# A change to a kernel

A Trainium2 kernel in raw Bass. Each change is traced through the code before it is run; then its result is given, and at the end why.

## The inputs

From the reference program:

~~~python
D_MODEL = 1024
BATCH = 1
SEQ = 1024
DEPTH = 2
CHUNK = 64
N_EVEN = (DEPTH + 1) // 2
N_ODD = DEPTH // 2
A_HEADS = 8
A_KV_HEADS = 2
A_HEAD_DIM = 64
A_WINDOW = 128
A_WIN_CHUNKS = A_WINDOW // CHUNK
ROPE_THETA = 10000.0
B_HEADS = 4
B_HEAD_DIM = 128
B_CONV = 4
NORM_EPS = 1e-6
C_WIDTH = D_MODEL
C_HEADS = 4
C_BLOCK = C_WIDTH // C_HEADS
C_CONV = 4
C_EXP = 8.0
N_GROUPS = 4
EXPERTS_PER_GROUP = 8
N_EXPERTS = N_GROUPS * EXPERTS_PER_GROUP
TOP_K_INNER = 2
D_EXPERT = 512
MOE_BLOCK = 128
DN_ALPHA = (2.0 * DEPTH) ** 0.25
DN_BETA = (8.0 * DEPTH) ** -0.25
LN_EPS = 1e-5
A_Q = A_HEADS * A_HEAD_DIM
A_KV = A_KV_HEADS * A_HEAD_DIM
B_W = B_HEADS * B_HEAD_DIM
HYB_IN = A_Q + 2 * A_KV + 4 * B_W + 2 * B_HEADS
HYB_MIX = A_Q + B_W
HYB_SPLITS = [A_Q, A_Q + A_KV, A_Q + 2 * A_KV, A_Q + 2 * A_KV + 3 * B_W,
              A_Q + 2 * A_KV + 4 * B_W, A_Q + 2 * A_KV + 4 * B_W + B_HEADS]
kernel_name = "hybrid_swa_deltanet_rglru_hmoe"
F32 = jnp.float32
~~~

The reference program's inputs, by name, type and shape:

~~~text
x: float32 [1, 1024, 1024]
positions: int32 [1, 1024]
hyb_w_in: float32 [1, 1024, 2824]
hyb_sinks: float32 [1, 8]
hyb_conv_w: float32 [1, 4, 1536]
hyb_a_log: float32 [1, 4]
hyb_dt_bias: float32 [1, 4]
hyb_norm_g: float32 [1, 128]
hyb_w_out: float32 [1, 1024, 1024]
rec_w_in: float32 [1, 1024, 2048]
rec_conv_w: float32 [1, 4, 1024]
rec_conv_b: float32 [1, 1024]
rec_w_a: float32 [1, 4, 256, 256]
rec_b_a: float32 [1, 1024]
rec_w_x: float32 [1, 4, 256, 256]
rec_b_x: float32 [1, 1024]
rec_lambda: float32 [1, 1024]
rec_w_out: float32 [1, 1024, 1024]
moe_rg_w: float32 [2, 1024, 4]
moe_rg_b: float32 [2, 4]
moe_re_w: float32 [2, 1024, 32]
moe_re_b: float32 [2, 32]
moe_w_gate: float32 [2, 32, 1024, 512]
moe_w_up: float32 [2, 32, 1024, 512]
moe_w_down: float32 [2, 32, 512, 1024]
ln_g: float32 [2, 2, 1024]
ln_b: float32 [2, 2, 1024]
~~~

## The kernel

This version passes the check below. Parts that the changes do not touch are left out, as marked.

~~~python
from contextlib import ExitStack
import numpy as np
import concourse.bass as bass
from concourse import mybir
from concourse.alu_op_type import AluOpType as ALU
ACT = mybir.ActivationFunctionType
F32 = mybir.dt.float32
F32R = mybir.dt.float32r
I32 = mybir.dt.int32
BF16 = mybir.dt.bfloat16
AX = mybir.AxisListType.X
P = 128
SEQ = 1024
D = 1024
NT = SEQ // P
KC = D // P
HALF = 512
A_HEADS, A_KV, A_HD = 8, 2, 64
B_HEADS = 4
CONV = 4
# ... lines 21 to 26 left out
F = 512
FC = F // P
OVERFLOW = 18
TABLE = EXPERTS + OVERFLOW + 2
BLOCKS = EXPERTS + 2 * OVERFLOW + 2
STATIC, LIGHT = 4, 14
L = P // 2
NOBODY = 1 << 20
PIECE = 2048
RAW, EARLY, IN_H, SPLIT = 12, 3, 4, 6
ORDER = [("z", 0), ("z", 1), ("r", 0), ("q", 0), ("r", 1), ("q", 1), ("r", 2), ("q", 2), ("r", 3), ("r", 4), ("q", 3),
         ("k", 0), ("k", 1), ("k", 2), ("k", 3), ("v", 0), ("v", 1), ("v", 2), ("v", 3), ("z", 2), ("z", 3)]
N_CH = len(ORDER)
KIND = [kind for kind, _ in ORDER]
LAST_ROTARY = max(n for n in range(N_CH) if KIND[n] == "r")
def ahead(n, kinds):
    return sum(kind in kinds for kind in KIND[:n])
# ... lines 44 to 78 left out
    def __init__(self, eng, sem, base=0):
        self.eng, self.sem, self.base, self.n = eng, sem, base, 0
# ... lines 81 to 84 left out
def program(nc, a, out):
    ctx = ExitStack()
    with ctx:
        def sb(name, shape, dt=F32, scope=ctx):
            return scope.enter_context(nc.sbuf_tensor(name, shape, dt))
        def sb_both(name, shape, scope=ctx):
            with ExitStack() as passing:
                plain = sb(name, shape, scope=passing)
            return plain, sb(name + "_r", shape, F32R, scope=scope)
        stage_sems = []
        def sem(name):
            stage_sems.append(nc.alloc_semaphore(name))
            return stage_sems[-1]
# ... lines 98 to 101 left out
        h_dram = nc.dram_tensor("h_rows", (SEQ, D), F32, kind="Internal").ap()
        y_dram = nc.dram_tensor("expert_rows", (2 * SEQ, D), F32, kind="Internal").ap()
        ps = ctx.enter_context(nc.psum_tensor("ps", [P, 8, HALF], F32))
        h, h_r = sb_both("h", [P, NT, D])
        with ExitStack() as passing:
            hT_b = sb("hT_b", [P, KC, 2 * SEQ], BF16, scope=passing)
        hT, hT_r = sb_both("hT", [P, KC, SEQ])
# ... lines 109 to 114 left out
        m = Machine(nc, a, sb, sb_both, sem, ps, h, h_r, hT, hT_r, hT_b, cst, rows, gates, src_idx, dst_idx, ctl, h_dram, y_dram)
        at_end = (nc.sbuf_usable_end - 4 * KC * SEQ) // 64 * 64
        w_first = nc.alloc_sbuf_tensor_at("w_out_first", [P, KC, D], F32, offset=at_end)
        w_first_r = nc.alloc_sbuf_tensor_at("w_out_first_r", [P, KC, D], F32R, offset=at_end)
        hybrid(m, w_first)
# ... lines 120 to 139 stand in the diff
    def __init__(self, nc, a, sb, sb_both, sem, ps, h, h_r, hT, hT_r, hT_b, cst, rows, gates, src_idx, dst_idx, ctl, h_dram, y_dram):
        self.nc, self.a, self.sb, self.sem = nc, a, sb, sem
        self.sb_both, self.h_r, self.hT_r, self.hT_b = sb_both, h_r, hT_r, hT_b
        self.ps, self.h, self.hT, self.cst, self.rows = ps, h, hT, cst, rows
# ... lines 144 to 158 left out
def hybrid(m, w_out):
    nc, a, sb, sem = m.nc, m.a, m.sb, m.sem
# ... lines 161 to 163 left out
    scope = ExitStack()
    with scope:
        z = sb("z", [P, B_HEADS, SEQ], scope=scope)
        bkq, bkq_r = m.sb_both("bkq", [P, 2, B_HEADS, SEQ], scope=scope)
        vb, vb_r = m.sb_both("vb", [P, NT, B_HEADS, P], scope=scope)
# ... lines 169 to 175 left out
        place = (nc.sbuf_usable_end - 3 * 4 * B_HEADS * P) // 64 * 64
        joins = Joins(m, nc.alloc_sbuf_tensor_at("joins", [P, 2, 3, B_HEADS, P // 2], F32, offset=place), bkq, t_dram, s_inv)
# ... lines 178 to 185 left out
        delta_net(m, z, bkq, vb, kbg, kg, attnT, beta, glast, joins, w_out)
def project(m, qT, kT, v_tok, z, bkq, bkq_r, vb, vb_r, beta, g_raw):
    nc, a, sb, sem, ps, hT = m.nc, m.a, m.sb, m.sem, m.ps, m.hT
    scope = ExitStack()
    with scope:
        w_vs = sb("w_vs", [P, KC, P + 8], scope=scope)
        work = sb("work", [P, 4, SEQ], scope=scope)
        w_ch, w_lo = m.sb_both("w_ch", [P, 2, KC, P], scope=scope)
# ... lines 194 to 200 left out
        LATER = LAST_ROTARY + 4
        w_hi = lambda n: (w_hi_first if n < LATER else w_hi_later)[:, n % 2]
        cos, sin, pos = m.h[:, 0, :], m.h[:, 1, :], m.h[:, 2, :].bitcast(I32)
        raw = sb("raw", [P, 2, CONV - 1 + SEQ], scope=scope)
# ... lines 205 to 218 left out
        s_w = [sem(f"w_ch_in{j}") for j in range(2)]
# ... lines 220 to 222 left out
        x_taken, x_split, w_taken, w_split = (sem(x) for x in ("x_taken", "x_split", "w_taken", "w_split"))
        ang, trig, soft_in, soft_out, zero = sem("angle"), sem("trig"), sem("soft_in"), sem("soft_out"), sem("padded")
        PI = float(np.float32(3.1415925))
        with nc.Block() as block:
            @block.sync
            def _(sp):
                sp.dma_start(w_vs[:], a["w_vs"]).then_inc(s_wv, 16)
                for q in range(4):
                    cols = slice(2 * q * P, 2 * (q + 1) * P)
                    if q == 0:
                        sp.dma_start(hT[:, 0:KC // 2, cols], a["xT"][:, 0:KC // 2, cols]).then_inc(s_x_first, 16)
                    some = slice(0 if q else KC // 2, KC)
                    if q == 3:
                        sp.dma_start(w_ch[:, 0], a["w_ch"][0]).then_inc(s_w[0], 16)
                    sp.dma_start(hT[:, some, cols], a["xT"][:, some, cols]).then_inc(s_x[q], 16)
                sp.dma_start(w_ch[:, 1], a["w_ch"][1]).then_inc(s_w[1], 16)
# ... lines 239 to 242 left out
                def turn_halves(n):
# ... lines 244 to 246 left out
                    for b in range(4):
                        to, of = SUB * b, SUB * (b ^ 1)
                        sp.dma_start(sq[to:to + SUB, n % 2, :], raw[of:of + SUB, n % 2, CONV - 1:]).then_inc(s_rot[n % 2], 16)
# ... lines 250 to 255 left out
                for n in range(2, N_CH):
                    sp.wait_ge(proj, NT + n - 1)
                    sp.dma_start(w_ch[:, n % 2], a["w_ch"][n]).then_inc(s_w[n % 2], 16)
# ... lines 259 to 263 left out
            def _(pe):
# ... lines 265 to 276 left out
                def main(n):
                    pe.wait_ge(w_split, n + 1)
                    pe.wait_ge(evac, NT if n < 2 else NT + n - 1)
                    for c, u in ([(c, u) for c in range(KC) for u in range(2)] if n else
                                 [(c, u) for u in range(2) for c in range(KC)]):
                        cols = slice(u * HALF, (u + 1) * HALF)
                        if n == 0 and c == 0:
                            pe.wait_ge(x_split, 4 * u + 4)
                        mm = three(pe, ps[:, 2 * (n % 2) + u, :], (w_hi(n)[:, c, :], w_lo[:, n % 2, c, :]),
                                   (x_hi[c][:, cols], x_lo[:, c, cols]), c == 0, c == KC - 1)
# ... lines 287 to 308 left out
            def _(act):
                steps = Steps(act, s_act)
                def take_w(n):
                    act.wait_ge(s_w[n % 2], 16 * (n // 2 + 1))
                    if n >= LATER:
                        act.wait_ge(fin, finished(LAST_ROTARY + 1))
                    act.activation(w_hi(n), w_ch[:, n % 2], ACT.Copy).then_inc(w_taken, 1)
                for t in range(NT):
                    if t % 2 == 0:
                        q = t // 2
                        cols = slice(2 * q * P, 2 * (q + 1) * P)
# ... lines 320 to 322 left out
                        for chunks, high in x_hi_parts:
                            act.activation(high[:, :, cols], hT[:, chunks, cols], ACT.Copy).then_inc(x_taken, 1)
# ... lines 325 to 327 left out
                    steps.link(act.activation(v_tok[:, t, :], ps[:, t % 4, 0:P], ACT.Copy))
                    act.activation(small[:, t, :], ps[:, t % 4, P:P + 8], ACT.Copy).then_inc(evac, 1)
# ... lines 330 to 348 left out
                for n in range(N_CH):
# ... lines 350 to 354 left out
                    else:
# ... lines 356 to 359 left out
                        act.activation(raw[:, n % 2, CONV - 1:].rearrange("p (u f) -> p u f", u=2), out, ACT.Copy).then_inc(evac, 1)
# ... lines 361 to 378 left out
            def _(v):
                steps = Steps(v, s_dve)
                steps.link(v.memset(eps[:], NORM_EPS))
                v.memset(raw[:, :, 0:CONV - 1], 0.0).then_inc(zero, 1)
                def split_w(n):
                    v.wait_ge(w_taken, n + 1)
                    take_low(v, w_lo[:, n % 2], w_ch[:, n % 2], w_hi(n)).then_inc(w_split, 1)
                for q in range(4):
                    cols = slice(2 * q * P, 2 * (q + 1) * P)
                    v.wait_ge(proj, 2 * q + 2)
                    for k, (chunks, high) in enumerate(x_hi_parts):
                        v.wait_ge(x_taken, 2 * q + k + 1)
                        take_low(v, x_lo[:, chunks, cols], hT[:, chunks, cols], high[:, :, cols]).then_inc(x_split, 1)
# ... lines 392 to 482 left out
def delta_keys(m, block, scope, v_tok, v_back, s_v, bkq, kbg, kg, attnT, beta, g_raw, Gc, glast, at_dram, bt_dram, s_sys, joins, inverse):
    nc, sb, sem, ps = m.nc, m.sb, m.sem, m.ps
# ... lines 485 to 532 left out
    def _(act):
        act.wait_ge(b_turned, 1)
        act.activation(bT[:], ps[0:NT * H, 7, 0:P], ACT.Copy).then_inc(bt_out, 1)
        act.wait_ge(gc_out, 1)
        act.activation(bg[:], Gc[:], ACT.Exp).then_inc(bg_exp, 1)
        for t in range(NT):
# ... lines 539 to 550 left out
            act.activation(ends[:, j], g[:, :, P - 1], ACT.Copy).then_inc(gexp, 1)
# ... lines 552 to 595 left out
    def _(sp):
# ... lines 597 to 602 left out
        for t in range(NT):
            sp.wait_ge(at_out, t + 1)
            for b in range(P // SUB):
                rows = slice(SUB * b, SUB * (b + 1))
                cols = slice(t * P + SUB * b, t * P + SUB * (b + 1))
                sp.dma_start(at_dram[:, t, b].rearrange("h j i -> j h i"), bkq[rows, 0, :, cols]).then_inc(s_sys, 16)
    return KeysDone((gexp, keys_out, attn_out), qg_out, expg)
def keys_and_attention(m, qT, kT, v_tok, bkq, kbg, kg, attnT, beta, g_raw, Gc, glast, at_dram, bt_dram, s_sys, joins, inverse):
    nc, sb, sem, ps, hT = m.nc, m.sb, m.sem, m.ps, m.hT
    scope = ExitStack()
    C = P // 2
    with scope:
# ... lines 615 to 620 left out
        s_dve, s_v, before = sem("att_dve"), sem("att_v_back"), sem("att_v_zero")
        sunk, shared, spread, share_out = (sem(f"att_{x}") for x in ("sunk", "shared", "spread", "share_out"))
        sink, below = m.rows[:, R_SINK:R_SINK + 8], mx[:, 0, 4, :]
        raw = lambda t: ps[:, 2 * (t % 2):2 * (t % 2) + 2, :].rearrange("p b (h w) -> p (b h) w", w=P)
        with nc.Block() as block:
# ... lines 626 to 746 left out
            def _(act):
# ... lines 748 to 759 left out
                def copy_p(t):
# ... lines 761 to 763 left out
                    act.activation(pT[:, t % 2].rearrange("p h w -> p (h w)"), ps[:, 4:6, :].rearrange("p b f -> p (b f)"),
                                   ACT.Copy).then_inc(p_out, 1)
                def copy_share(t):
# ... lines 767 to 771 left out
                    act.activation(share[:, t % 2, :], ps[:, 7, :], ACT.Copy).then_inc(share_out, 1)
# ... lines 773 to 778 left out
SUB = 32
class Inverse:
    def __init__(self, m, scope, at_dram, bt_dram, t_dram, s_sys, s_inv):
        sb, sem = m.sb, m.sem
# ... lines 783 to 810 left out
    def eliminate(self, v, steps, j):
        rows, cols = SUB - 1 - j, j + 1
# ... lines 813 to 831 left out
class Joins:
# ... lines 833 to 838 left out
    def load_blocks(self, sp, t):
        j = t % 2
        for b in range(P // SUB):
            rows, cols = slice(SUB * b, SUB * (b + 1)), slice(SUB * (b % 2), SUB * (b % 2 + 1))
            sp.dma_start(self.both[rows, j, :, cols], self.t_dram[:, :, t, b].rearrange("k h i c -> i (k h) c")).then_inc(self.s_t[j], 16)
# ... lines 844 to 849 left out
def delta_net(m, z, bkq, vb, kbg, kg, attnT, beta, glast, joins, w_out):
    nc, sb, sem, ps, hT = m.nc, m.sb, m.sem, m.ps, m.hT
    scope = ExitStack()
    H = B_HEADS
    PAIRS = NT // 2
    with scope:
# ... lines 856 to 876 left out
        s_norm, s_out_w = sem("dn_norm_g_in"), sem("dn_w_out_in")
# ... lines 878 to 886 left out
        with nc.Block() as block:
            @block.sync
            def _(sp):
                sp.dma_start(norm_g[:], m.a["norm_g"]).then_inc(s_norm, 16)
                sp.dma_start(w_out[:, 0:KC // 2, :], m.a["w_out"][0][:, 0:KC // 2, :]).then_inc(s_out_w, 16)
# ... lines 892 to 895 left out
                sp.wait_ge(s_out_w, 16)
# ... lines 897 to 985 left out
            def _(v):
# ... lines 987 to 1025 left out
                def gate(t):
# ... lines 1027 to 1029 left out
                for p in range(PAIRS + 1):
# ... lines 1031 to 1037 left out
                    if p >= 2:
                        for t in stages(p - 1)[1]:
                            gate(t)
# ... lines 1041 to 1052 left out
                for t in stages(PAIRS)[1]:
                    gate(t)
            @block.scalar
            def _(act):
                act.wait_ge(zeroed, 1)
                act.wait_ge(s_norm, 16)
                def copy_uw(t):
# ... lines 1060 to 1063 left out
                    act.activation(wT[:, j], bank(XB(t)), ACT.Copy)
                    act.activation(u[:, j], bank(TB(t)), ACT.Copy).then_inc(uw_out, 1)
# ... lines 1066 to 1075 left out
                def copy_y(t):
                    act.wait_ge(y_turned, t + 1)
                    act.activation(hT[:, 4:8, span(t)], bank(YB), ACT.Copy, scale=norm_g[:, 0:1]).then_inc(y_done, 1)
                for p in range(PAIRS + 1):
                    join, use = stages(p)
                    for t in use:
                        rms(t)
                    for t in join:
# ... lines 1084 to 1090 stand in the diff
        w_ch, w_lo = w_first
        w_hi = sb("rw_hi", [P, 2, KC, P], F32R, scope=scope)
        x_hi = sb("rx_hi", [P, KC, SEQ], F32R, scope=scope)
        x_lo = m.hT_r
        r, i, root, den = (m.h[:, 2 * k:2 * k + 2, :] for k in range(4))
        w_ax, ax_lo = m.sb_both("w_ax", [P, 2, 4, 2, 2 * P], scope=scope)
        vec = sb("rec_vec", [P, 8, KC], scope=scope)
        rate = sb("rate", [P, 6, KC], scope=scope)
        xr, xr_r = m.sb_both("xr", [P, KC, SEQ], scope=scope)
        ln, ln_r = m.sb_both("rec_ln", [P, 2, D], scope=scope)
        ax_hi = ln_r[:].rearrange("p s (x k w) -> p s x k w", x=2, k=2)
        branch = [[gate_r[:, k, :] for k in range(1, 5)], [gate_r[:, k, :] for k in range(4, KC)],
                  [xr_r[:, 0, :], xr_r[:, 1, :], gate_r[:, 6, :], gate_r[:, 7, :]], [xr_r[:, k, :] for k in range(4)]]
        raw = gate[:, 5:KC, :].rearrange("p c s -> p (c s)")[:, 0:2 * (CONV - 1 + SEQ)].rearrange("p (j s) -> p j s", j=2)
        s_vec, s_ax, s_w = sem("vec_in"), sem("ax_in"), [sem(f"rw_in{j}") for j in range(2)]
        proj, evac, conv, zero = sem("r_proj"), sem("r_evac"), sem("r_conv"), sem("r_zero")
        s_dve, ax_mm, ax_out, decays, scanned = sem("r_dve"), sem("ax_mm"), sem("ax_out"), sem("r_decays"), sem("scanned")
        x_taken, x_split, w_taken, w_split = (sem(x) for x in ("rx_taken", "rx_split", "rw_taken", "rw_split"))
        lam_in, lam_exp, rate_out, rooted, prepared = (sem(x) for x in ("lam_in", "lam_exp", "rate_out", "rooted", "prepared"))
# ... lines 1110 to 1115 stand in the diff
            @block.gpsimd
            def _(pool):
                for c in range(KC):
                    pool.wait_ge(ax_out, 2 * c + 2)
                    pool.tensor_tensor(i[:, c % 2, :], i[:, c % 2, :], xr[:, c, :], ALU.mult).then_inc(driven, 1)
            @block.sync
            def _(sp):
                sp.dma_start(vec[:], a["rec_vec"]).then_inc(s_vec, 16)
                for n in range(2, N):
                    sp.wait_ge(proj, n - 1)
                    sp.dma_start(w_ch[:, n % 2], a["rec_w_ch"][n]).then_inc(s_w[n % 2], 16)
                    if n == 2:
# ... lines 1128 to 1137 stand in the diff
                    j = n % 2
                    pe.wait_ge(w_split, n + 1)
                    if n >= 2:
                        pe.wait_ge(evac, n - 1)
                    for c in range(KC):
                        if n == 0:
                            pe.wait_ge(x_split, c + 1)
                        for hf in range(2):
                            cols = slice(hf * HALF, (hf + 1) * HALF)
                            mm = three(pe, ps[:, 2 * j + hf, :], (w_hi[:, j, c, :], w_lo[:, j, c, :]),
                                       (x_hi[:, c, cols], x_lo[:, c, cols]), c == 0, c == KC - 1)
                    mm.then_inc(proj, 1)
                def gates_of(c):
# ... lines 1151 to 1153 left out
                    for x in range(2):
                        if c:
                            pe.wait_ge(ax_out, 2 * c + x - 1)
                        for kt in range(2):
                            for hf in range(2):
                                cols = slice(hf * HALF, (hf + 1) * HALF)
                                mm = three(pe, ps[:, 4 + 2 * x + hf, :], (ax_hi[:, hd % 2, x, kt, out], ax_lo[:, x, hd, kt, out]),
                                           (branch[hd][kt][:, cols], branch[hd][2 + kt][:, cols]), kt == 0, kt == 1)
                        mm.then_inc(ax_mm, 1)
                idle(m, pe, 7, 2)
# ... lines 1164 to 1169 left out
            def _(act):
                def take_w(n):
                    if n >= 2:
                        act.wait_ge(s_w[n % 2], 16 * (n // 2))
                    act.activation(w_hi[:, n % 2], w_ch[:, n % 2], ACT.Copy).then_inc(w_taken, 1)
                def take_branch(hd):
                    act.wait_ge(conv, 2 * hd + 2)
                    if hd:
                        act.wait_ge(ax_mm, 4 * hd)
                    if hd == 1:
                        act.wait_ge(conv, KC)
                    if hd == 2:
                        act.wait_ge(driven, 2)
                        act.wait_ge(ax_split, 3)
                    for kt in range(2):
                        act.activation(branch[hd][kt], xr[:, 2 * hd + kt, :], ACT.Copy).then_inc(ax_taken, 1)
# ... lines 1186 to 1188 left out
                    act.activation(ax_hi[:, hd % 2], w_ax[:, :, hd], ACT.Copy).then_inc(ax_taken, 1)
                take_w(0)
                for c in range(KC):
                    act.activation(x_hi[:, c, :], hT[:, c, :], ACT.Copy).then_inc(x_taken, 1)
# ... lines 1193 to 1196 left out
                for n in range(KC):
# ... lines 1198 to 1200 left out
                    act.activation(raw[:, n % 2, CONV - 1:].rearrange("p (u f) -> p u f", u=2),
                                   ps[:, 2 * (n % 2):2 * (n % 2) + 2, :], ACT.Copy).then_inc(evac, 1)
# ... lines 1203 to 1207 left out
                for c in range(KC):
                    n, j = KC + c, c % 2
                    for x, dst in enumerate((r, i)):
                        act.wait_ge(ax_mm, 2 * c + x + 1)
# ... lines 1212 to 1225 left out
                    act.activation(gate[:, c, :].rearrange("p (u f) -> p u f", u=2), ps[:, 2 * j:2 * j + 2, :],
# ... lines 1227 to 1230 left out
            def _(v):
                steps = Steps(v, s_dve)
                v.memset(raw[:, :, 0:CONV - 1], 0.0).then_inc(zero, 1)
                def split_w(n):
                    v.wait_ge(w_taken, n + 1)
                    take_low(v, w_lo[:, n % 2], w_ch[:, n % 2], w_hi[:, n % 2]).then_inc(w_split, 1)
                def split_branch(hd):
                    if hd:
                        v.wait_ge(ax_mm, 4 * hd)
                    if hd == 3:
                        v.wait_ge(driven, 4)
                    for kt in range(2):
                        v.wait_ge(ax_taken, 3 * hd + kt + 1)
                        take_low(v, branch[hd][2 + kt], xr[:, 2 * hd + kt, :], branch[hd][kt]).then_inc(ax_split, 1)
                    v.wait_ge(ax_taken, 3 * hd + 3)
                    take_low(v, ax_lo[:, :, hd], w_ax[:, :, hd], ax_hi[:, hd % 2]).then_inc(ax_split, 1)
                split_w(0)
                for c in range(KC):
                    v.wait_ge(x_taken, c + 1)
                    take_low(v, x_lo[:, c, :], hT[:, c, :], x_hi[:, c, :]).then_inc(x_split, 1)
# ... lines 1251 to 1260 left out
                for n in range(KC):
                    v.wait_ge(evac, n + 1)
                    dst = xr[:, n, :]
                    steps.link(v.tensor_scalar(dst, raw[:, n % 2, 0:SEQ], vec[:, 0, n:n + 1], vec[:, 4, n:n + 1],
                                               ALU.mult, ALU.add))
                    for k in range(1, CONV):
                        ins = v.scalar_tensor_tensor(dst, raw[:, n % 2, k:k + SEQ], vec[:, k, n:n + 1], dst,
# ... lines 1268 to 1280 left out
                def gate_chunk(c):
                    v.wait_ge(evac, KC + c + 1)
                    v.wait_ge(scanned, c + 1)
                    v.tensor_tensor(gate[:, c, :], gate[:, c, :], den[:, c % 2, :], ALU.mult).then_inc(gated, 1)
                v.wait_ge(rows_stored[1], 16 * 2)
                for c in range(KC):
# ... lines 1287 to 1297 left out
                    v.wait_ge(driven, c + 1)
# ... lines 1299 to 1304 left out
def idle(m, pe, bank, n):
    for _ in range(n):
        pe.matmul(m.ps[:, bank, :], m.c(C_ID), m.cst[:, 0:HALF], start=True, stop=True)
# ... lines 1308 to 1314 left out
def take_low(v, low, whole, high):
    return v.tensor_tensor(low, whole, high.bitcast(F32), ALU.subtract)
# ... lines 1317 to 1347 left out
class Route:
    def __init__(self, m, layer, scope):
        sb = lambda x, shape: m.sb(f"{x}_rt{layer}", shape, scope=scope)
        self.lg = sb("lg", [P, NT, ROUTES])
        self.gmax = sb("gmax", [P, NT])
        self.top = sb("top", [P, 2, NT])
        self.down = sb("down", [P, 2, NT])
# ... lines 1355 to 1367 stand in the diff
        if y_hi is None:
            spent, y_hi = m.sb_both(n_("y_hi"), [P, KC, SEQ], scope=scope)
        ln = sb(n_("ln"), [P, 2, D], scope=scope)
        ln_col = sb(n_("ln_col"), [P, 2, KC], scope=scope)
# ... lines 1372 to 1385 left out
        s_w = [sem(n_(f"w_in{n}")) for n in range(KC)]
        y_taken, y_split, w_taken, w_split = (sem(n_(x)) for x in ("y_taken", "y_split", "w_taken", "w_split"))
        proj, summed, varied, rooted, scaled = (sem(n_(x)) for x in ("proj", "summed", "varied", "rooted", "scaled"))
        normed, high_normed, gained, ready, stored = (sem(n_(x)) for x in
            ("normed", "high_normed", "gained", "ready", "h_stored"))
        turned, low_out, high_out, scored, read = (sem(n_(x)) for x in ("turned", "low_out", "high_out", "scored", "read"))
# ... lines 1392 to 1401 stand in the diff
        xn = [spent[:, :, span(t)] for t in range(NT)]
        slot = [m.hT_b[:, 0:2, 2 * t * P:(2 * t + 1) * P] for t in range(NT)]
        blk = [m.hT_b[:, 2, 2 * t * P:2 * (t + 1) * P][:, 0:6 * EXPERTS].rearrange("p (x k e) -> p x k e", k=3, e=EXPERTS) for t in range(NT)]
        strict, all_ones = masks[:, 0, :], masks[:, 1, :]
# ... lines 1406 to 1412 left out
        FIRST_ROWS = len(order) - 3
        with nc.Block() as block:
# ... lines 1415 to 1417 left out
                for t in range(NT):
                    pool.wait_ge(gained, t + 1)
                    pool.tensor_tensor(h[:, t, :], h[:, t, :], ln[:, 1, :], ALU.add).then_inc(ready, 1)
# ... lines 1421 to 1427 stand in the diff
                    if t == 0:
                        sp.dma_start(ln[:], a["ln"][layer, 0].partition_broadcast(P)).then_inc(s_ln, 16)
                        sp.dma_start(ln_col[:], a["ln_col"][layer]).then_inc(s_ln, 16)
                        sp.dma_start(w_route[:], a["w_route"][layer]).then_inc(s_wr, 16)
                for k in range(EARLY):
                    load_piece(sp, m, layer, 0, k, raw[:, k, :], landed[k])
                for t in range(NT):
                    sp.wait_ge(ready, t + 1)
                    sp.dma_start(m.h_dram[t * P:(t + 1) * P, :], h[:, t, :]).then_inc(stored, 16)
                    if t % 2:
                        sp.wait_ge(stored, 16 * (t + 1))
                        n = EARLY + t // 2
                        load_piece(sp, m, layer, n // 4, n % 4, in_h(h, t // 2), landed[n])
            @block.tensor
            def _(pe):
                def project(t, hf, chunks):
                    cols = slice(hf * HALF, (hf + 1) * HALF)
                    for c in chunks:
# ... lines 1446 to 1452 stand in the diff
                    pe.wait_ge(normed, t + 1)
                    if t == LAST:
                        pe.wait_ge(high_normed, 1)
# ... lines 1456 to 1501 left out
                def table(k):
                    pe.wait_ge(placed, k + 1)
                    for t in range(BATCHES[k].start, BATCHES[k].stop):
                        for x in range(2):
                            for out, parts in enumerate(((2, 1), (0, 1))):
                                for part in parts:
                                    mm = pe.matmul(ps[:, out, 0:EXPERTS], slot[t][:, x, :], blk[t][:, x, part, :],
# ... lines 1509 to 1515 stand in the diff
                        pe.wait_ge(summed, 2 * t - 2)
                    if t == 0:
                        for c in range(KC):
# ... lines 1519 to 1543 left out
                idle(m, pe, 0, 2)
# ... lines 1545 to 1549 left out
                idle(m, pe, 3, 1)
                rank(2)
                idle(m, pe, 3, 1)
                table(2)
            @block.vector
            def _(v):
# ... lines 1556 to 1560 left out
                def split_operands(some):
                    for kind, n in some:
                        if kind == "y":
                            v.wait_ge(y_taken, n + 1)
# ... lines 1565 to 1571 stand in the diff
                    for hf in range(2):
                        x = h[:, t, hf * HALF:(hf + 1) * HALF]
                        if t == LAST and hf:
                            choose(1)
# ... lines 1576 to 1603 left out
                bias = m.rows[:, R_ROUTE + layer * ROUTES:R_ROUTE + (layer + 1) * ROUTES]
                falling = cst[:, C_DOWN:C_DOWN + EXPERTS]
                def choose_one(t, g, e, f, sc):
                    down = few[:, 0, GROUPS:]
                    link(v.scalar_tensor_tensor(f, g, route.gmax[:, t:t + 1], falling[:, 0:GROUPS], ALU.is_ge, ALU.mult))
# ... lines 1609 to 1613 left out
                    for x in range(2):
                        one, top, down = route.one[:, x, t, :], route.top[:, x, t:t + 1], route.down[:, x, t:t + 1]
# ... lines 1616 to 1621 left out
                    v.tensor_tensor(both[:, t, :], route.one[:, 0, t, :], route.one[:, 1, t, :], ALU.add).then_inc(chosen, 1)
                def choose(k):
# ... lines 1624 to 1627 left out
                    lg, f, sc = route.lg[:, at, :], few[:, 0:n, 0:GROUPS], score[:, 0:n, :]
# ... lines 1629 to 1632 left out
                    link(v.tensor_reduce(route.gmax[:, at], g, AX, ALU.max))
                    if n == 1:
                        return choose_one(at.start, g[:, 0], e[:, 0], f[:, 0], sc[:, 0])
                    link(v.tensor_tensor(f, g, wide(route.gmax[:, at], GROUPS), ALU.is_ge))
# ... lines 1637 to 1642 left out
                    for x in range(2):
                        one = route.one[:, x, at, :]
                        link(v.tensor_reduce(route.top[:, x, at], e, AX, ALU.max))
                        link(v.tensor_tensor(sc, e, wide(route.top[:, x, at], EXPERTS), ALU.is_ge))
                        link(v.tensor_tensor(sc, sc, fall(EXPERTS), ALU.mult))
                        link(v.tensor_reduce(route.down[:, x, at], sc, AX, ALU.max))
                        link(v.tensor_tensor(one, sc, wide(route.down[:, x, at], EXPERTS), ALU.is_equal))
                        if x == 0:
                            link(v.scalar_tensor_tensor(e, one, -2e30, e, ALU.mult, ALU.add))
                    v.tensor_tensor(both[:, at, :], route.one[:, 0, at, :], route.one[:, 1, at, :], ALU.add).then_inc(chosen, 1)
                def count(k):
                    at, seen = BATCHES[k], route.seen[:]
# ... lines 1655 to 1662 left out
                def place(k):
                    at = BATCHES[k]
                    n = at.stop - at.start
                    one, hits = route.one[:, :, at, :], cand[:, :, 0:n, :]
# ... lines 1667 to 1669 left out
                    link(v.tensor_reduce(route.rank[:, :, at], hits, AX, ALU.add))
                    for x in range(2):
                        slots = m.hT_b[:, x, :].rearrange("p (t k w) -> p t k w", k=2, w=P)[:, at, 0, :]
                        v.tensor_tensor(slots, cst[:, None, C_IOTA:C_IOTA + P].to_broadcast([P, n, P]),
                                        route.rank[:, x, at, None].to_broadcast([P, n, P]), ALU.is_equal)
                    for t in range(at.start, at.stop):
                        for x in range(2):
                            at_token = C_TOKEN + 3 * (x * NT + t)
                            token = cst[:, at_token:at_token + 3, None].to_broadcast([P, 3, EXPERTS])
                            ins = v.tensor_tensor(blk[t][:, x], route.one[:, x, t:t + 1, :].to_broadcast([P, 3, EXPERTS]), token, ALU.mult)
                    ins.then_inc(placed, 1)
                split_operands(order[:FIRST_ROWS])
                normalise(0)
                split_operands(order[FIRST_ROWS:])
                for t in range(LAST):
# ... lines 1685 to 1692 left out
                    if t == LAST - 1:
                        evict(t)
                        place(0)
                normalise(LAST)
                gain(LAST)
                place(1)
                choose(2)
                count(2)
                place(2)
# ... lines 1702 to 1707 left out
            def _(act):
                for kind, n in order:
                    if kind == "y":
                        act.activation(y_hi[:, :, span(n)], y_in[:, :, span(n)], ACT.Copy).then_inc(y_taken, 1)
# ... lines 1712 to 1718 stand in the diff
                    act.activation(st[:, 14:15], st[:, 13:14], ACT.Sqrt, bias=eps[:, 0:1]).then_inc(rooted, 1)
                    act.wait_ge(scaled, t + 1)
                    some = LOW if t == LAST else slice(0, KC)
# ... lines 1722 to 1733 left out
                    if t < LAST:
                        act.wait_ge(routed, t + 1)
                        act.activation(by_route[:, t % 2, :], halves, ACT.Copy).then_inc(routed_out, 1)
def in_h(h, n):
    return h[:, 2 * n:2 * n + 2, :].rearrange("p t d -> p (t d)")
def load_piece(sp, m, layer, e, k, dst, landed):
    name = ("moe_w_gate", "moe_w_up", "moe_w_down")[k // 2]
    w = m.a[name][layer, bass.ds(e, 1)]
# ... lines 1742 to 1744 left out
    sp.dma_start(dst.rearrange("p (c f) -> p c f", c=steps), src[:, at:at + steps, :]).then_inc(landed, 16)
class Overflow:
    def __init__(self, m, layer, route, scope, scratch):
        sb = lambda x, shape: m.sb(f"{x}_ov{layer}", shape, scope=scope)
        sem = lambda x: m.sem(f"{x}_ov{layer}")
        self.m, self.route = m, route
# ... lines 1751 to 1765 left out
        self.compared, self.ordered, self.offset, self.passed = sem("compared"), sem("ordered"), sem("offset"), sem("passed")
# ... lines 1767 to 1770 left out
    def count(self, pe):
        pe.matmul(self.m.ps[:, 5, 0:EXPERTS], self.m.c(C_ONES), self.route.seen[:], start=True, stop=True
                  )
        pe.matmul(self.m.ps[0:EXPERTS, 5, 2 * EXPERTS:2 * EXPERTS + 1], self.route.seen[:], self.m.c(C_ONES, 1), start=True, stop=True
# ... lines 1775 to 1781 left out
    def owners(self, pe):
        pe.wait_ge(self.offset, 1)
# ... lines 1784 to 1798 left out
    def compare(self, v):
        self.steps = steps = Steps(v, self.s_dve)
        m, rt, ov, link = self.m, self.route, self.ov, steps.link
# ... lines 1802 to 1815 left out
    def offsets(self, v):
# ... lines 1817 to 1828 left out
        v.tensor_reduce(self.col[:, 2:3], self.less[:], AX, ALU.add).then_inc(self.offset, 1)
        v.wait_ge(self.offset, 1)
    def firsts(self, v):
        NK, link = 2 * NT, self.steps.link
        one = self.route.one[:].rearrange("p x t e -> p (x t) e")
# ... lines 1834 to 1836 left out
    def places(self, v):
# ... lines 1838 to 1840 left out
        link(v.tensor_tensor(ranks, ranks, self.route.rank[:].rearrange("p x t -> p (x t)"), ALU.add))
# ... lines 1842 to 1862 left out
    def listing(self, v):
        m, link, ids = self.m, self.steps.link, self.ids
        cst, inc, N = m.cst, self.ov[0:1, 1, :], EXPERTS - STATIC
        order = m.ps[0:1, 5, 3 * EXPERTS:3 * EXPERTS + N]
# ... lines 1867 to 1870 left out
        v.tensor_copy(ids[:, STATIC:EXPERTS:2], order[:, LIGHT:])
        v.tensor_copy(ids[:, STATIC + 1:EXPERTS:2], order[:, 0:LIGHT])
# ... lines 1873 to 1889 left out
    def gate(self, v):
# ... lines 1891 to 1897 left out
def expert_blocks(m, layer, raw, raw_r, landed, route, out, w_next):
    nc, a, sb, sem, ps, cst, hT = m.nc, m.a, m.sb, m.sem, m.ps, m.cst, m.hT
    scope = ExitStack()
    n_ = lambda x: f"{x}_e{layer}"
    with scope:
        with ExitStack() as passing:
            y_c = sb(n_("y_c"), [P, NT, 2, D], scope=passing)
        more, more_r = m.sb_both(n_("raw_more"), [P, RAW - EARLY - IN_H - 1, PIECE], scope=scope)
        w_hi = sb(n_("w_hi"), [P, SPLIT, PIECE], F32R, scope=scope)
        with ExitStack() as passing:
            ln_c = sb(n_("ln_c"), [P, 2, D], scope=passing)
# ... lines 1909 to 1971 left out
        with nc.Block() as block:
# ... lines 1973 to 2055 left out
            def _(pe):
# ... lines 2057 to 2061 left out
                def into_hidden(j, p, bank, c0, both):
                    pe.wait_ge(split, p.number() + 1)
                    for c in range(c0, c0 + 4):
                        cols = slice((c - c0) * F, (c - c0 + 1) * F)
# ... lines 2066 to 2071 left out
                def out_of_hidden(p, c0, both):
                    pe.wait_ge(split, p.number() + 1)
                    for c in range(c0, c0 + 2):
                        for half in range(2):
                            at = (c - c0) * D + half * HALF
                            cols = slice(at, at + HALF)
# ... lines 2078 to 2144 left out
            def _(act):
                def take(p):
                    act.wait_ge(landed[p.raw], p.landings())
                    if p.before(SPLIT):
                        act.wait_ge(used, p.number(SPLIT - 1))
                    act.activation(w_hi[:, p.split, :], ring[p.raw], ACT.Copy).then_inc(taken, 1)
                def take_x(b, j, both):
                    act.wait_ge(x_turned, b + 1)
                    if both:
                        act.activation(x_hi[:, j, :, hi_cols], by_chunk(0, 2)[:, :, hi_cols], ACT.Copy).then_inc(x_high, 1)
                    else:
                        act.activation(x_hi[:, j].rearrange("p c w -> p (c w)"), ps[:, 0:2, :].rearrange("p b f -> p (b f)"),
                                       ACT.Copy).then_inc(x_high, 1)
                def take_hidden(b):
                    act.wait_ge(h_turned, b + 1)
                    act.activation(hid_hi[:].rearrange("p c w -> p (c w)"), ps[:, 4, :], ACT.Copy).then_inc(h_high, 1)
                def take_folded(b):
                    act.wait_ge(hid_out, b + 1)
                    act.activation(hid_hi[:, :, hi_cols], halved(hid[:, 0:F // 2]), ACT.Copy).then_inc(h_high, 1)
                def copy_y(b, j, done, both):
# ... lines 2165 to 2167 left out
                    if both:
                        act.activation(y[0:L, j, :], out[0:L], ACT.Copy).then_inc(y_high, 1)
                    else:
                        act.activation(y[:, j, :], out, ACT.Copy).then_inc(y_out, 1)
                def copy_gate(done):
                    act.wait_ge(used, done)
                    act.activation(by_chunk_last(gu[:, 0, :]), natural(ps[:, 2, :]), ACT.Copy).then_inc(gate_out, 1)
                def copy_up(done, n):
                    act.wait_ge(used, done)
                    act.wait_ge(gate_out, n)
                    act.activation(by_chunk_last(gu[:, 1, :]), natural(ps[:, 3, :]), ACT.Copy).then_inc(up_out, 1)
# ... lines 2179 to 2322 left out
def combine(m, layer, out, w_next, scope, y, ln, diag, rows_there, rows_back):
    nc, a, sb, sem, ps, h, hT = m.nc, m.a, m.sb, m.sem, m.ps, m.h, m.hT
    n_ = lambda x: f"{x}_c{layer}"
# ... lines 2326 to 2336 left out
    LAST = NT - 1
# ... lines 2338 to 2345 left out
    def transfer(sp):
        sp.wait_ge(rows_there, 1)
        rows = m.y_dram.rearrange("(k t p) d -> t k p d", k=2, p=P)
        for t in range(NT):
            for k in range(2):
                sp.dma_start(y[:, t, k, :], rows[t, k]).then_inc(s_y[t], 16)
            if t == 1 and last:
                sp.dma_start(ln[:, 0, :], a["ln"][layer, 1, 0].partition_broadcast(P)).then_inc(s_ln, 16)
            if t == 2 and last:
                sp.dma_start(ln[:, 1, :], a["ln"][layer, 1, 1].partition_broadcast(P)).then_inc(s_shift, 16)
# ... lines 2356 to 2398 left out
    def normalise(v):
# ... lines 2400 to 2406 left out
        def gain(t, cols=slice(0, D)):
            v.tensor_tensor(h[:, t, cols], h[:, t, cols], ln[:, 0, cols], ALU.mult).then_inc(gained, 1)
# ... lines 2409 to 2453 left out
    def root_and_evict(act):
# ... lines 2455 to 2462 left out
        for t in range(NT):
# ... lines 2464 to 2469 left out
            cols = half(0) if t == LAST else slice(0, D)
# ... lines 2471 to 2477 left out
def lay_out(x, positions, hyb_w_in, hyb_sinks, hyb_conv_w, hyb_a_log, hyb_dt_bias, hyb_norm_g,
# ... lines 2479 to 2488 left out
    cols = lambda v: v.reshape(KC, P).T
# ... lines 2490 to 2497 left out
        "w_ch": tiles(ch)[[{"r": 0, "q": 5, "k": 9, "v": 13, "z": 17}[kind] + i for kind, i in ORDER]],
# ... lines 2499 to 2524 left out
~~~

## The check

Each version is built for the chip and then run in the instruction-level simulator with its race detector on. The run must end, and the outputs must be finite and agree with the reference within bounds. A version can fail by a data race, a semaphore race, a deadlock, NaN or inf, wrong values, a read of memory that it has not written, or a refusal by the build. The simulator fills memory that was never written with NaN and refuses most reads of bytes that still belong to an earlier tile. The race detector takes semaphore waits and drains, with what follows from them, as order. Queue order serves between TensorE's matmuls and transposes, except in the row-tile case below; on another engine it does not order a compute instruction's write after an earlier compute instruction's read, whatever the distance. It also counts as data races, when nothing orders them, two engines on one PSUM bank and 32-partition quadrant, reads included; two matmuls from different row tiles of one tiling mode into one bank and quadrant; and two Pool instructions in which different Q7 cores both read or both write the same 16 partitions, the cores being counted from each operand's start partition. A wait on an engine's compute instruction covers its earlier compute instructions. Most reads of SBUF or PSUM bytes last written under another tensor's name are refused, padding included.

## Change 1, to the kernel above

~~~diff
--- before.py
+++ after.py
@@ -120,20 +120,22 @@
         end_stage()
         place = (nc.sbuf_usable_end - 4 * KC * SEQ) // 64 * 64 - 4 * 2 * KC * P
         w_ch = tuple(nc.alloc_sbuf_tensor_at(x, [P, 2, KC, P], dt, offset=place) for x, dt in (("rw_ch", F32), ("rw_ch_r", F32R)))
+        w_second, w_second_r = (nc.alloc_sbuf_tensor_at(x, [P, KC, D], dt, offset=place - 4 * KC * D)
+                                for x, dt in (("w_out_second", F32), ("w_out_second_r", F32R)))
         for layer in range(2):
             y = (hT, None, hT_r, None)
             if layer == 1:
                 place = (nc.sbuf_usable_end - 4 * KC * SEQ) // 64 * 64
                 gate = nc.alloc_sbuf_tensor_at("gelu", [P, KC, SEQ], F32, offset=place)
                 gate_r = nc.alloc_sbuf_tensor_at("gelu_r", [P, KC, SEQ], F32R, offset=place)
-                recurrent(m, gate, gate_r, w_ch)
+                recurrent(m, gate, gate_r, w_ch, w_second[:, KC // 2:KC, :])
                 y = (gate, hT_r, gate_r, gate)
             experts = ExitStack()
             with experts:
                 raw, raw_r = sb_both(f"raw{layer}", [P, EARLY, PIECE], scope=experts)
                 landed = [sem(f"landed{layer}{slot}") for slot in range(RAW)]
                 route = Route(m, layer, experts)
-                mix_and_route(m, layer, raw, landed, y, route, (w_first, w_first_r) if layer == 0 else None)
+                mix_and_route(m, layer, raw, landed, y, route, (w_second, w_second_r) if layer else (w_first, w_first_r))
                 expert_blocks(m, layer, raw, raw_r, landed, route, out if layer == 1 else None, w_ch[0])
             end_stage()
 class Machine:
@@ -1084,7 +1086,7 @@
                         copy_uw(t)
                     for t in use:
                         copy_y(t)
-def recurrent(m, gate, gate_r, w_first):
+def recurrent(m, gate, gate_r, w_first, w_out_half):
     nc, a, sb, sem, ps, hT = m.nc, m.a, m.sb, m.sem, m.ps, m.hT
     scope = ExitStack()
     with scope:
@@ -1110,6 +1112,7 @@
         driven, gated, tanhed = sem("r_driven"), sem("r_gated"), sem("r_tanhed")
         ax_taken, ax_split = sem("r_ax_taken"), sem("r_ax_split")
         s_ln, row_ready, rows_stored = sem("rec_ln_in"), sem("row_ready"), [sem(f"rows_stored{k}") for k in range(2)]
+        s_out_w = sem("w_out_half_in")
         N = 2 * KC
         ROWS = {1: (0,), 2: (1,), 3: (2, 3), 4: (4,), 5: (5, 6), 6: (7,)}
         with nc.Block() as block:
@@ -1128,10 +1131,13 @@
                         sp.dma_start(ln[:], a["ln"][0, 1].partition_broadcast(P)).then_inc(s_ln, 16)
                     if n == 3:
                         sp.dma_start(w_ax[:], a["w_ax"]).then_inc(s_ax, 16)
+                    if n == KC + 3:
+                        sp.dma_start(w_out_half, a["w_out"][1][:, 0:KC // 2, :]).then_inc(s_out_w, 16)
                     if n in (KC, KC + 1):
                         for t in range(0, 6) if n == KC else range(6, NT):
                             sp.wait_ge(row_ready, t + 1)
                             sp.dma_start(m.h_dram[t * P:(t + 1) * P, :], m.h[:, t, :]).then_inc(rows_stored[t // 6], 16)
+                sp.wait_ge(s_out_w, 16)
             @block.tensor
             def _(pe):
                 def project_chunk(n):
@@ -1355,13 +1361,14 @@
         self.rank = sb("rank", [P, 2, NT])
         self.one = sb("one", [P, 2, NT, EXPERTS])
         self.seen = sb("seen", [P, EXPERTS])
-def mix_and_route(m, layer, raw, landed, y, route, half_there):
+def mix_and_route(m, layer, raw, landed, y, route, w_out_pair):
     nc, a, sb, sem, ps, h, hT, cst = m.nc, m.a, m.sb, m.sem, m.ps, m.h, m.hT, m.cst
     scope = ExitStack()
     n_ = lambda x: f"{x}_o{layer}"
     with scope:
-        w_out, w_lo = half_there if half_there else m.sb_both(n_("w_out"), [P, KC, D], scope=scope)
-        there = KC // 2 if half_there else 0
+        w_out, w_lo = w_out_pair
+        there = KC // 2
+        chunk_at = lambda n: (n + (KC // 2 if layer else 0)) % KC
         w_hi = sb(n_("w_out_hi"), [P, KC, D], F32R, scope=scope)
         C = P // 2
         y_in, y_hi, y_lo, spent = y
@@ -1392,10 +1399,7 @@
         routed, routed_out, folds = (sem(n_(x)) for x in ("routed", "routed_out", "folds"))
         masked, counted = sem(n_("masked")), sem(n_("counted"))
         chosen, ranked, placed, tabled, s_dve = (sem(n_(x)) for x in ("chosen", "ranked", "placed", "tabled", "dve"))
-        order = [("y", 0), ("y", 1), ("w", 0), ("w", 1), ("y", 2), ("w", 2), ("w", 3), ("y", 3),
-                 ("w", 4), ("w", 5), ("y", 4), ("w", 6), ("w", 7), ("y", 5), ("y", 6), ("y", 7)]
-        if half_there:
-            order = [("y", 0)] + [("w", n) for n in range(KC)] + [("y", t) for t in range(1, NT)]
+        order = [("y", 0)] + [("w", n) for n in range(KC)] + [("y", t) for t in range(1, NT)]
         LOW, HIGH = slice(0, KC // 2), slice(KC // 2, KC)
         span = lambda t: slice(t * P, (t + 1) * P)
         LAST = NT - 1
@@ -1421,7 +1425,7 @@
             @block.sync
             def _(sp):
                 for n in range(there, KC):
-                    sp.dma_start(w_out[:, n, :], a["w_out"][layer][:, n, :]).then_inc(s_w[n], 16)
+                    sp.dma_start(w_out[:, chunk_at(n), :], a["w_out"][layer][:, n, :]).then_inc(s_w[n], 16)
                 residual = a["x"] if layer == 0 else m.h_dram
                 for t in range(NT):
                     sp.dma_start(h[:, t, :], residual[span(t), :]).then_inc(s_h[t], 16)
@@ -1446,7 +1450,7 @@
                         if t == 0 and hf == 0:
                             pe.wait_ge(w_split, c + 1)
                         mm = three(pe, ps[:, 2 * (t % 2) + hf, :], (y_hi[:, c, span(t)], y_lo[:, c, span(t)]),
-                                   (w_hi[:, c, cols], w_lo[:, c, cols]), c == 0, c == KC - 1)
+                                   (w_hi[:, c, cols], w_lo[:, chunk_at(c), cols]), c == 0, c == KC - 1)
                         if c == KC - 1:
                             mm.then_inc(proj, 1)
                 def turn(t):
@@ -1509,7 +1513,7 @@
                                                    start=(t == x == 0 and part != 1), stop=(t == LAST and x == part == 1))
                     if k == 2:
                         mm.then_inc(tabled, 1)
-                idle(m, pe, 7, 2 if half_there else 5)
+                idle(m, pe, 7, 2)
                 for t in range(NT):
                     pe.wait_ge(y_split, t + 1)
                     if t >= 2:
@@ -1565,7 +1569,7 @@
                             take_low(v, y_lo[:, :, span(n)], y_in[:, :, span(n)], y_hi[:, :, span(n)]).then_inc(y_split, 1)
                         else:
                             v.wait_ge(w_taken, n + 1)
-                            take_low(v, w_lo[:, n, :], w_out[:, n, :], w_hi[:, n, :]).then_inc(w_split, 1)
+                            take_low(v, w_lo[:, chunk_at(n), :], w_out[:, chunk_at(n), :], w_hi[:, n, :]).then_inc(w_split, 1)
                 def normalise(t):
                     st = stats[:, t % 2]
                     v.wait_ge(s_h[t], 16)
@@ -1712,7 +1716,7 @@
                     else:
                         if n >= there:
                             act.wait_ge(s_w[n], 16)
-                        act.activation(w_hi[:, n, :], w_out[:, n, :], ACT.Copy).then_inc(w_taken, 1)
+                        act.activation(w_hi[:, n, :], w_out[:, chunk_at(n), :], ACT.Copy).then_inc(w_taken, 1)
                 for t in range(NT):
                     st = stats[:, t % 2]
                     act.wait_ge(varied, t + 1)
~~~

### Trace

1. The diff in order.
- Top level: new aliased pair `w_out_second`/`w_out_second_r`, [P, KC, D], at `place - 4 * KC * D`. `recurrent` gets chunk slots 4..7.
- `mix_and_route` always gets a pair: `w_first` for layer 0, `w_second` for layer 1.
- `recurrent`: new semaphore `s_out_w`, one DMA at `n == KC + 3`, one closing wait.
- `mix_and_route` head: the scoped w_out allocation goes, `there` = 4, and `chunk_at` rotates by 4 in layer 1.
- `order`: the old layer-1 list goes.
- Chunk DMAs, the matmul operand `w_lo`, `take_low` and the ACT copy use `chunk_at`.
- `idle` on bank 7 becomes 2 for both layers.

2. Fixed addresses, per partition, with E = `nc.sbuf_usable_end` (a multiple of 64 assumed for the arithmetic). `gate` takes E-32768 to E. `w_ch` takes 4*2*8*128 = 8192 bytes, E-40960 to E-32768. `w_second` takes 32768 bytes, E-73728 to E-40960. Its upper half, slots 4..7, is E-57344 to E-40960. The pair touches neither `w_ch` nor `gate`.

3. Chunk mapping in layer 1: `chunk_at(n)` = (n + 4) % 8 sends 0,1,2,3 to 4,5,6,7 and 4,5,6,7 to 0,1,2,3. The recurrent DMA writes source chunks 0..3 into `w_second[:, KC // 2:KC, :]`, slots 4..7. The mix loop `for n in range(there, KC)` writes source chunks 4..7 into slots 0..3. All eight slots are filled once. In layer 0 the function is the identity, as in the old half-there path.

4. Every reader has to use the same map. ACT: `w_hi[:, n, :]` from `w_out[:, chunk_at(n), :]`. DVE: low to slot `chunk_at(n)`, from the same w_out slot and `w_hi[:, n]`. PE: `w_hi[:, c, cols], w_lo[:, chunk_at(c), cols]` with `y_hi[:, c, ...]`. At c = 0 this is w_hi 0 with low slot 4, both source chunk 0; at c = 7, w_hi 7 with slot 3. The contraction pairs correctly and `w_hi` needs no rotation.

5. Names. DMA and ACT use `w_out_second` (F32). DVE reads F32 and overwrites the same bytes as `w_out_second_r`, which PE reads. ACT has read the slot by then: `v.wait_ge(w_taken, n + 1)`. No plain-name read of that slot follows in the printed code. The exact overlap inside `take_low` is that of the `w_first` pair.

6. Is the early half known to be complete? In layer 1, ACT skips `s_w[n]` for n < 4. The recurrent SP ends with `sp.wait_ge(s_out_w, 16)`; one DMA adds 16, and this is its only increment. The Trainium skill's DMA page says only the full 16 means all data has landed. The wait precedes the end of the recurrent Block, before the mix Block. Nobody else waits on or increments this semaphore, so no semaphore race arises. `range(2, 16)` includes 11, so the wait can be met.

7. SP order. At n = 11 it waits `proj >= 10`, issues w_ch slot 1, then the half load, without blocking on the latter. At n = 12 it waits `proj >= 11` as before. The h row stores at n = 8 and 9 come earlier and are unchanged. No new cycle appears.

8. Does the half load hit live bytes in `recurrent`? Printed scope: w_hi 8192, x_hi 32768, w_ax 16384, vec 256, rate 192, xr 32768, ln 8192, sum 98752. h and hT add 65536, giving 164288 plus X for constants, rows, gates and indices, whose lines are left out. Safe if 164288 + X <= E - 57344, that is E >= 221632 + X. The load has no wait for readers of xr or ln, and `ax_hi` in ln's bytes is still used by later gates. An overlap would be a certain data race, since `proj >= 10` covers only chunks 0..9.

9. The value of E is not printed. A 224 KiB end, 229376, leaves X up to 7744. The Trainium skill gives about 208 KiB usable after scratch; with E = 212992 the half would start at 155648, inside the scope. The total cannot be formed. The code's shape points one way: exactly the upper half is loaded early, the lower half only after `recurrent` has closed, and a rotation is paid for that choice. That fits a layout in which the 16 KiB below `w_ch` lie above the scope and the next 16 KiB do not. This remains the open risk.

10. The same question in layer-1 mix. Known scope: 65536, raw 24576, Route about 3552, w_hi 32768, ln 8192, near 134624, plus X and small buffers. w_second begins at E-73728: 155648 for the larger E, with about 21000 left; 139264 for the smaller, about 4600 left. It hangs on the same unprinted number. Compared with before, the scope has lost the 32768-byte w_out.

11. Layer-1 order: y0, w0..w7, y1..y7, sixteen entries, FIRST_ROWS 13. The first split ends at y4. `normalise(0)` needs project(0), which needs y0 and eight w splits, all in the first 13. The old layer-1 list also left y5, y6, y7 for after. ACT and DVE walk one list, so w_taken and y_taken counts stay in step: w 1..8, y 1..8. Tile 0's PE waits `w_split, c + 1` for c = 0..7 are met. No deadlock.

12. In layer 1, y_lo and spent share gate's bytes. Could the new order let `xn[0]` overwrite unsplit rows? xn[0] is span(0) only; y0 is first in both lists and y5..y7 lie in other spans. The hazard set is unchanged. `slot` and `blk` over hT bytes likewise go by tile.

13. The idle change gives two start/stop matmuls on bank 7 instead of five; no semaphore depends on them. Reuse by the experts follows the mix Block, as with `w_first` in layer 0, and the layer-0 `w_ch` prefetch lies above w_second.

14. Weighing. Mapping, names, semaphores and order all close. The riskiest access is the unguarded half load at n = 11 over E-57344 to E-40960; its completion is closed by `sp.wait_ge(s_out_w, 16)`, but the freedom of its bytes rests on left-out sizes. If that fails, a data race with xr or ln is met first. The layout of the split favours a pass, which is the forecast.

Verdict before the run: it passes the check (chance of passing: 64 in 100).

### Result

The version failed with a data race.

~~~text
RaceCondition: Single-core race (core 0)
WRITE(w_out_second_4153) without proper synchronization with prior op READ(rec_ln_r) which is DVE instruction #1144, but this WRITE is only synchronized with DVE instructions through #1134. The current op is SDMA packets on HWDGE queue of SP (qSPDynamicHW) engines 0,1,2,3,4,5,6,7,8,9,10,11,12,13,14,15 (#422 on engine 0).
Prior Instruction I-9509 : DVE TensorTensor wait:S[r_ax_taken]>=6 out=[dt.float32r@w_ax_r_set+512:[[4096, 128], [2048, 2], [1, 512]]] in=[dt.float32@w_ax_set+512:[[4096, 128], [2048, 2], [1, 512]], dt.float32@rec_ln_r_set+1024:[[2048, 128], [1, 1024]]] op=AluOpType.subtract  update:S[r_ax_split]++1
Current Instruction I-8077 :  SP DMACopy out=[dt.float32@w_out_second_4153_set+4096:[[8192, 128], [1, 4096]]] in=[dt.float32@in_w_out_set+1048576:[[8192, 128], [1, 4096]]] queue=qSPDynamicHW mode=Copy oob_is_err=True cce_op=AluOpType.bypass single_packet=False ant_dge_precooked=True  update:S[w_out_half_in]+=16
~~~

## Trying a fix

Step 8 found it: SP's write of `w_out_second` slots 4..7 (instruction #422) has no wait covering DVE #1144, whose `ax_hi[:, 1]` operand is `rec_ln_r_set+1024`. The load must follow every use of `ln` and `xr`, so it needs `driven` at KC.

~~~diff
--- before.py
+++ after.py
@@ -1132,10 +1132,10 @@
                     if n == 3:
                         sp.dma_start(w_ax[:], a["w_ax"]).then_inc(s_ax, 16)
-                    if n == KC + 3:
-                        sp.dma_start(w_out_half, a["w_out"][1][:, 0:KC // 2, :]).then_inc(s_out_w, 16)
                     if n in (KC, KC + 1):
                         for t in range(0, 6) if n == KC else range(6, NT):
                             sp.wait_ge(row_ready, t + 1)
                             sp.dma_start(m.h_dram[t * P:(t + 1) * P, :], m.h[:, t, :]).then_inc(rows_stored[t // 6], 16)
+                sp.wait_ge(driven, KC)
+                sp.dma_start(w_out_half, a["w_out"][1][:, 0:KC // 2, :]).then_inc(s_out_w, 16)
                 sp.wait_ge(s_out_w, 16)
             @block.tensor
~~~

Pool's eighth `driven` follows `ax_out` 16, hence likely all sixteen gate matmul groups and their DVE splits. With the scope ending below `w_ch`, 16384 bytes reach only `ln` and the last 8192 of `xr`. All chunk loads precede the new wait, so no cycle forms. Left-out DVE lines might still read `xr`, and the layer-1 mix scope might reach `w_second`'s lower half; that space total is the larger risk. Chance of passing: 77 in 100.

The patched version failed with a data race.

~~~text
RaceCondition: Single-core race (core 0)
WRITE(eps_o1) without proper synchronization with prior op WRITE(w_out_second_4153) that updates w_in4_o1 to 16, but this WRITE only waited on w_in4_o1 >= 0 since its last clear or decrement (87 increments before that are not counted). The prior op is SDMA packets on HWDGE queue of SP (qSPDynamicHW) engines 0,1,2,3,4,5,6,7,8,9,10,11,12,13,14,15 (#427 on engine 0).
Prior Instruction I-9663 :  SP DMACopy out=[dt.float32@w_out_second_4153_set:[[8192, 128], [1, 1024]]] in=[dt.float32@in_w_out_set+1052672:[[8192, 128], [1, 1024]]] queue=qSPDynamicHW mode=Copy oob_is_err=True cce_op=AluOpType.bypass single_packet=False ant_dge_precooked=True  update:S[w_in4_o1]+=16
Current Instruction I-10401 : DVE Memset out=[dt.float32@eps_o1_set:[[1, 128], [1, 1]]] mode=Const constant=925353388  update:S[dve_o1]++1
~~~

### A second try, on top of the first

The first fault is gone, and one it hid shows. SP #427 (I-9663) loads source chunk 4 into `w_out_second` slot 0, its first 1024 floats; DVE I-10401 memsets `eps_o1` over those bytes with no counted increment of `w_in4_o1`. The mix scope thus ends above `w_second`'s base, 73728 below the end, the open risk of step 10. A wait cannot help: both stay in use. The original scope held a 32768-byte `w_out` and passed beneath `gelu`; without it, the scope ends at or below 65536 under the end. `w_second` must start there, 8192 higher, over `w_ch`, which the layer-1 mix does not read. Its early half then also overwrites `w_ch` in `recurrent`, so SP must wait for all sixteen projections, `proj` at N, besides `driven`.

~~~diff
--- before.py
+++ after.py
@@ -121,5 +121,5 @@
         place = (nc.sbuf_usable_end - 4 * KC * SEQ) // 64 * 64 - 4 * 2 * KC * P
         w_ch = tuple(nc.alloc_sbuf_tensor_at(x, [P, 2, KC, P], dt, offset=place) for x, dt in (("rw_ch", F32), ("rw_ch_r", F32R)))
-        w_second, w_second_r = (nc.alloc_sbuf_tensor_at(x, [P, KC, D], dt, offset=place - 4 * KC * D)
+        w_second, w_second_r = (nc.alloc_sbuf_tensor_at(x, [P, KC, D], dt, offset=place + 4 * 2 * KC * P - 4 * KC * D)
                                 for x, dt in (("w_out_second", F32), ("w_out_second_r", F32R)))
         for layer in range(2):
@@ -1137,4 +1137,5 @@
                             sp.dma_start(m.h_dram[t * P:(t + 1) * P, :], m.h[:, t, :]).then_inc(rows_stored[t // 6], 16)
                 sp.wait_ge(driven, KC)
+                sp.wait_ge(proj, N)
                 sp.dma_start(w_out_half, a["w_out"][1][:, 0:KC // 2, :]).then_inc(s_out_w, 16)
                 sp.wait_ge(s_out_w, 16)
~~~

The pair now ends exactly where `gelu` begins, and its base is where the passing layout's scope, less 32768 bytes, has to end. `proj` at 16 follows the last PE reads of `w_ch_r`, and PE needs no further SP load to reach it, so the wait is met. The remaining risks are a left-out access to `w_ch` in layer 1 and a left-out late reader of `ln`; both look small. Chance of passing: 88 in 100.

The patched version passed the check.

The run confirms both: `eps_o1` is clear of the pair, and the early load follows the readers of `ln` and `w_ch`. The patch cures both faults; neither the shift nor `proj` at N was tested alone, and the version was not run on a chip. It gives up the load's overlap with the last projections and gate matmuls. That the layer-1 mix leaves `w_ch` unread was taken partly from left-out lines.

## Why change 1 failed

The first fault turns on the check's rule that bytes may be reused only once every earlier reader is ordered before the write. `proj >= 10` orders projections and the work they follow, not the gate split that reads `ax_hi[:, 1]`, a view of `ln_r`. Before the change, layer 1 loaded nothing of `w_out` in `recurrent`: the loads stood in the mix Block, after that stage.

The second fault is one of space. Two buffers in use together need separate bytes, and a wait cannot supply them. Before the change, `w_out` was allocated in the mix scope, so the names that followed, `eps_o1` among them, lay beyond it. At a fixed address the pair no longer pushes them along, and nothing keeps the scope off its base.

A chip could be harmed by the first fault: nothing orders the DMA against the split, so gate weights could be overwritten, or a later `ax_hi` copy could spoil `w_out` (not run on a chip). The second could harm it too: `eps_o1` and chunk 4 of `w_out` share bytes, so whichever is written later spoils the other.

The trace in hindsight. Step 8 found the right access; steps 9 and 14 kept it as a risk but leaned the wrong way. Step 9 read "The code's shape points one way" as evidence of free space, although step 8 had stated that `proj >= 10` would not order an overlap.

The printed sizes went further. The sum 164288 + X is right. With the Trainium skill's roughly 208 KiB usable, counted from the first usable byte, the half starts near 155648, while `ln` starts at 156096 + X and ends at 164288 + X. So with that size the half starts inside the scope for any X, as step 9 itself said. The alternative, a 224 KiB end with X up to 7744, left out the scratch that the skill subtracts.

Step 10's worry, tight space in the layer-1 mix, was a second real fault, and the first try's run settled it: `eps_o1` lay in slot 0. That step noted that the scope had lost the 32768-byte `w_out`, but did not draw the bound from it. If the old scope ended below `gelu`, as its passing suggests, the new one ends at or below E-65536. The pair began at E-73728, 8192 bytes short of what that bound secures. The patched version starts it at E-65536.

The mapping and completion checks stand against the printed lines.

To carry over. When a tensor at a fixed SBUF address stays live across stages, place its range against the scoped tensors of every one of those stages, using the usable SBUF size. Where a prefetch reuses bytes, require order after the last read and write of each, aliased views included; progress of another pipeline is not enough unless those accesses come before it. Where both tensors stay in use, only separate bytes will do.
